# A change to a kernel

A Trainium2 kernel in raw Bass. Each change is traced through the code before it is run; then its result is given, and at the end why.

## The inputs

From the reference program:

~~~python
D_MODEL = 1024
BATCH = 1
SEQ = 256
DEPTH = 2
N_A = DEPTH // 2
N_B = DEPTH - N_A
HEAD_DIM = 64
CHUNK = 128
N_SG = 12
SG_WIDTH = N_SG * HEAD_DIM
DIL_PAIRS = ((128, 1), (512, 4), (2048, 16))
HEADS_PER_DIL = 4
N_DIL_HEADS = HEADS_PER_DIL * len(DIL_PAIRS)
DIL_Q_WIDTH = N_DIL_HEADS * HEAD_DIM
DIL_OUT_WIDTH = HEADS_PER_DIL * HEAD_DIM
N_MEM = 256
MEM_HEADS = 4
MEM_WIDTH = MEM_HEADS * HEAD_DIM
N_EXPERTS = 16
N_EXPERT_GROUPS = 4
EXPERTS_PER_GROUP = N_EXPERTS // N_EXPERT_GROUPS
TOP_K = 2
D_EXPERT = 1024
MOE_BLOCK = 128
ALPHA = (2 * DEPTH) ** 0.25
BETA = (8 * DEPTH) ** -0.25
LN_EPS = 1e-5
ATT_SCALE = 1.0 / math.sqrt(HEAD_DIM)
RET_HEADS = 8
RET_DK = 64
RET_DV = 128
RET_CHUNK = 128
RET_THETA = 10000.0
DSA_HEADS = 8
DSA_DIM = 64
ROT_DIM = DSA_DIM // 4
ROPE_THETA = 500000.0
IDX_HEADS = 4
IDX_DIM = 64
TOPK_MAX = 256
Q_BLOCK = 128
RWKV_HEADS = 8
RWKV_DIM = 64
DECAY_LORA = 64
AAA_LORA = 64
GATE_LORA = 128
RWKV_GN_EPS = 64e-5
D_FF = 2816
RMS_EPS = 1e-6
def setup_inputs(seed=0):
    out = dict(first_inputs(seed))
    for name, value in second_inputs(seed + 1).items():
        if name != "x":
            out[name + "_2"] = value
    return out
def setup_inputs(seed=0):
    import zlib
    import numpy as np
    out = dict(_drawn_inputs(seed))
    spreads = {}
    factors = {'sg_ln_g': 7.659,
     'sg_ln_b': 3.231,
     'norm_ffa_2': 2.7,
     'rwkv_w2_2': 8.0,
     'rwkv_a0_2': 2.848,
     'rwkv_k_k_2': 26.378,
     'rwkv_k_a_2': 5.21,
     'rwkv_ln_w_2': 16.819,
     'rwkv_ln_b_2': 23.986,
     'norm_ffb_2': 4.198,
     'norm_final_2': 22.842}
    for name, (base, spread) in spreads.items():
        noise = np.random.default_rng([zlib.crc32(name.encode()), seed]).standard_normal(out[name].shape)
        drawn = base * np.exp(spread * noise) if base else spread * noise
        out[name] = __import__('jax').numpy.asarray(drawn.astype(out[name].dtype))
    for name, factor in factors.items():
        out[name] = (out[name] * factor).astype(out[name].dtype)
    return out
~~~

## The kernel

This version passes the check below. Parts that the changes do not touch are left out, as marked.

~~~python
from contextlib import ExitStack
import math
import numpy as np
import concourse.bass as bass
from concourse import mybir
F32 = mybir.dt.float32
F32R = mybir.dt.float32r
I32 = mybir.dt.int32
ALU = mybir.AluOpType
ACT = mybir.ActivationFunctionType
AX = mybir.AxisListType
P = 128
# ... lines 13 to 17 left out
HD = 64
SG = 768
N_SG = SG // HD
DIL_HEADS, DIL_OUT = 12, 4
DILATIONS = (1, 4, 16)
DIL_WINDOW = 128
MEM_HEADS, MEM_W = 4, 256
# ... lines 25 to 29 left out
DH = 8
# ... lines 31 to 45 left out
BANKS = 4
BLK = 256
# ... lines 48 to 51 left out
RW_CHUNKS = 14
# ... lines 53 to 151 left out
def build(nc, a, out, regions=("A", "moe0", "B", "moe1", "two"), layers_two=LAYERS):
    (c1_at, _), (c2_at, _) = constants()
    NC = max(max(v[1] for v in c1_at.values()), max(v[1] for v in c2_at.values()))
    with ExitStack() as ctx:
# ... lines 156 to 166 left out
        XT, XH = sb_twice("x_chan", [P, KC, SEQ])
# ... lines 168 to 206 left out
        SEMS = {r: stage_semaphores("_" + r, slots) for r, slots in RING_OF.items()}
        s_full, s_free, s_slot, s_acc_full, s_acc_free, s_used, s_v2p, s_a2p, s_v2a, s_a2v = SEMS["A"]
# ... lines 209 to 227 left out
        class Engine:
# ... lines 229 to 298 left out
            def skip(self, k=1):
                self.pieces.n += k
# ... lines 301 to 306 left out
            def read_out(self, n):
                return self.pieces.value(n // BANKS + 2)
# ... lines 309 to 358 left out
        class Stream(Engine):
# ... lines 360 to 383 left out
            def blocks(self, w, lo, hi):
                for c in range(lo, hi, BLK):
                    self.load(w[:, c:min(c + BLK, hi)], KC, min(BLK, hi - c))
# ... lines 387 to 393 left out
        class Relay(Engine):
            def freed(self, jobs=1, pieces=1):
                for _ in range(pieces):
                    b, r = self.pieces.take()
                self.e.wait_ge(s_full[b], self.pieces.value(r + 1))
                self.jobs.n += jobs
                self.e.sem_inc(s_used, jobs)
# ... lines 401 to 448 left out
        QT, KT, VV = lay(6, SEQ), lay(6, SEQ), lay(T, SG)
# ... lines 450 to 490 left out
        pe, v, s, g, sp = (Tensor(nc.tensor, "pe"), Lanes(nc.vector, "v"), Lanes(nc.scalar, "s"),
                           Relay(nc.gpsimd, "g"), Stream(nc.sync, "sp"))
# ... lines 493 to 532 left out
        def chunk_ready(entry, k):
            if k % 2 == 0:
                pe.e.wait_ge(s_free[(entry + k // 2) % BANKS], pe.read_out(entry + k // 2))
# ... lines 536 to 545 left out
        def v_scores(heads, probs, bias=None, settle=True):
# ... lines 547 to 565 left out
            elif settle:
                for n in range(v.pieces.n - len(heads), v.pieces.n):
                    v.e.wait_ge(s_free[(n) % BANKS], v.read_out(n))
# ... lines 569 to 594 left out
        def pe_values(heads, probs, val, out_head, first, final, bank0=4):
# ... lines 596 to 601 left out
            def values(h, i, n):
                pe.e.wait_ge(s_free[(n) % BANKS], pe.read_out(n))
# ... lines 604 to 681 left out
        MV = [MV0, H[:, 1, 0:T * MEM_W].rearrange("p (a b) -> p a b", b=MEM_W)]
# ... lines 683 to 685 left out
        def mem_v(l):
            return lambda h, jt: MV[l][:, jt, h * HD:(h + 1) * HD]
        MH = list(range(MEM_HEADS))
        def copy_piece(en, dst):
            b = en.take()
            en.e.wait_ge(s_full[b], en.filled())
            if en is s:
                nc.scalar.activation(dst, heads2(b), ACT.Copy).then_inc(s_free[b], 1)
            else:
                nc.vector.tensor_copy(dst, heads2(b)).then_inc(s_free[b], 1)
# ... lines 696 to 743 left out
        def pe_a():
# ... lines 745 to 747 left out
            mem, x = (MEM_H, MEM_L), (XH, X_L)
            pe_chan(mem, 0)
# ... lines 750 to 754 left out
            pe.e.wait_ge(s_free[done % BANKS], pe.read_out(done))
            for i in range(2 * SG // BLK):
# ... lines 757 to 769 left out
            pe_chan(x)
            q_piece = pe.pieces.n - 1
            pe_chan(mem)
            pe.e.wait_ge(s_v2p, pe.c["v2p"].next())
            for i in range(3):
                b = pe.take()
                pe.e.wait_ge(s_free[b], pe.emptied())
                for j in range(4):
                    h = i * 4 + j
                    last = pe.mm(ps[:, b, j * P:(j + 1) * P], SWT[:, h, :],
                                 UG[:, :, SG + h * HD:SG + (h + 1) * HD], start=True, stop=True)
                last.then_inc(s_full[b], 1)
            pe.e.wait_ge(s_free[(q_piece) % BANKS], pe.read_out(q_piece))
# ... lines 783 to 787 left out
            for n in range(3):
                pe.e.wait_ge(s_free[(pe.pieces.n - 1 - n) % BANKS], pe.read_out(pe.pieces.n - 1 - n))
# ... lines 790 to 793 left out
            for n in (pe.pieces.n - 2, pe.pieces.n - 1):
                pe.e.wait_ge(s_free[n % BANKS], pe.read_out(n))
        def s_a():
# ... lines 797 to 799 left out
            s_part_high()
            s_high(MEM_H, None)
            s_part_high()
            s_part_high()
            copy_piece(s, MK[0])
            s_high(XH, None, 6)
            s_load_gb(a["sg_ln_g"], a["sg_ln_b"], SG)
            s_part_high()
            copy_piece(s, MV[0])
            s_high(XH, None, KC, 6)
            for i in range(2 * SG // BLK):
                s_part_high()
# ... lines 812 to 816 left out
            s_part_high()
            s_root()
            nc.scalar.activation(READY[:, :], EPS[:, :], ACT.Exp)
            copy_piece(s, QM)
            s_part_high()
            copy_piece(s, MK[1])
            s_part_high()
            s.skip(3)
            s_scores(MH, PRB)
            copy_piece(s, MV[1])
# ... lines 827 to 829 left out
            s_part_high()
            s_root_table()
            s_part_high()
            s.skip(5)
        def v_a():
            v_gb_free()
            v_part_low()
            v_low(MEM_L, MEM_H, None)
            v_part_low()
            v_part_low()
            v.skip()
            v_low(X_L, XH, None, 6)
            v_part_low()
            v.skip()
            v_low(X_L, XH, None, KC, 6)
            for _ in range(2):
                v_part_low()
# ... lines 847 to 857 left out
            v_part_low()
# ... lines 859 to 864 left out
            for _ in range(4):
                v_part_low()
            v.skip(3)
            v.e.wait_ge(s_load["gb"], 32)
            v_norm(UG[:, :, SG:2 * SG], SG, LN_EPS, GB[:, 0, 0:SG], GB[:, 1, 0:SG])[-1].then_inc(s_v2p, 1)
            v_part_low()
            v.skip(2)
            for i in range(3):
                b = v.take()
                v.e.wait_ge(s_full[b], v.filled())
                for j in range(4):
                    h = i * 4 + j
                    u = UG[:, :, h * HD:(h + 1) * HD]
                    last = nc.vector.scalar_tensor_tensor(
                        u, ps[:, b, j * P:(j + 1) * P].rearrange("p (c d) -> p c d", d=HD),
# ... lines 880 to 889 left out
            v_part_low()
# ... lines 891 to 896 left out
            v_residual_and_stats(lambda i: i < 2 and v_part_low())
        def g_a():
            g.skip(4)
            g.freed()
            g.skip(3)
            g.freed()
            g.skip(1)
            for _ in range(2):
                g.freed()
            g.skip(2)
            g.freed()
            g.skip(2)
            for _ in range(5):
                g.freed()
            g.skip(3 + 4)
            g.freed()
            g.skip(4 + 3)
            for _ in range(3):
                g.freed()
            g.freed(1, 2)
        def sp_a():
            sp.blocks(a["w_mem_k"][0], 0, MEM_W)
            sp.e.wait_ge(s_load["mem"], 16)
            sp.blocks(a["w_mem_v"][0], 0, MEM_W)
            sp.blocks(a["w_in_a"], 0, (RAW - 2) * BLK)
# ... lines 922 to 929 left out
            sp.blocks(a["w_in_a"], (RAW - 2) * BLK, 2 * SG + MEM_W)
            sp.blocks(a["w_mem_k"][1], 0, MEM_W)
# ... lines 932 to 938 stand in the diff
            for _ in range(2):
                banks.append(pe.take())
# ... lines 941 to 952 left out
        def pe_value_pair(p, turned, out, val, probs):
            for n in turned:
                pe.e.wait_ge(s_free[n % BANKS], pe.read_out(n))
# ... lines 956 to 959 left out
        def pe_b():
            pe.stage("B")
            pe_params()
# ... lines 963 to 980 stand in the diff
                if p % 2 == 0:
                    done = v_pieces[p // 2]
                    pe.e.wait_ge(s_free[done % BANKS], pe.read_out(done))
                return pe_value_pair(p, turned,
                                     lambda h: ps[rows_of(h), 4 + h // DIL_OUT, h % DIL_OUT // 2 * SEQ:(h % DIL_OUT // 2 + 1) * SEQ],
                                     lambda h, jt: VV[:, jt, h * HD:(h + 1) * HD], PTR4)
            score(0)
            pe_tok(x)
            v_pieces = [pe.pieces.n - 1]
            score(1)
            pe.e.wait_ge(s_acc_free, pe.c["accf"].next())
            for p in range(DIL_HEADS // 2):
                turned = [pe_turned(DIL_P[:, h % 4]) for h in (2 * p, 2 * p + 1)]
# ... lines 994 to 1004 stand in the diff
            for d in range(3):
                b = pe.take()
                pe.e.wait_ge(s_free[b], pe.emptied())
                for o in range(DIL_OUT):
                    h = d * DIL_OUT + o
                    for t in range(T):
                        last = pe.mm(ps[rows_of(o), b, o // 2 * SEQ + t * P:o // 2 * SEQ + (t + 1) * P],
                                     DIL_FACTOR[:, t, h:h + 1].broadcast_to([P, HD]), ident, start=True, stop=True)
# ... lines 1013 to 1033 left out
            for n in (pe.pieces.n - 2, pe.pieces.n - 1):
                pe.e.wait_ge(s_free[n % BANKS], pe.read_out(n))
        def s_b():
# ... lines 1037 to 1040 left out
            s_part_high()
            gain, bias = norm_col("ln2_g", 0), norm_col("ln2_b", 0)
            for c in range(0, KC, 2):
                b = s.take()
                s.e.wait_ge(s_full[b], s.filled())
                for j in range(2):
                    last = nc.scalar.activation(XH[:, c + j, :], ps[:, b, j * SEQ:(j + 1) * SEQ], ACT.Identity,
                                                scale=gain[:, c + j:c + j + 1], bias=bias[:, c + j:c + j + 1])
                last.then_inc(s_a2v, 1)
            nc.scalar.activation(READY[:, :], EPS[:, :], ACT.Exp)
            s_part_high()
            s_part_high()
# ... lines 1053 to 1060 stand in the diff
            s_part_high()
            copy_piece(s, KT[:, 0:2])
            s_scores(MH[:2], PRB)
# ... lines 1064 to 1071 stand in the diff
                for t in range(T):
                    last = nc.scalar.activation(DIL_P[:, h % 4, t, :], SBUFF[:, h % 2, t, :], ACT.Exp, bias=NMX[:, h, t:t + 1],
                                                accum_out=LSUM[:, h, t:t + 1])
# ... lines 1075 to 1080 stand in the diff
                for h in (2 * p, 2 * p + 1):
                    if h + 2 < DIL_HEADS:
                        exponential(h + 2)
# ... lines 1084 to 1096 stand in the diff
            nc.scalar.activation(LW[:, :, :], LSE[:, :, :], ACT.Exp).then_inc(s_a2v, 1)
            s_values(MH[:2])
            for d in range(3):
# ... lines 1100 to 1105 left out
        def v_b():
# ... lines 1107 to 1110 left out
            v_part_low()
            gain, bias = norm_col("ln2_g", 0), norm_col("ln2_b", 0)
            for i in range(KC // 2):
                b = v.take()
                v.e.wait_ge(s_a2v, v.c["a2v"].next())
                for j in range(2):
                    c = 2 * i + j
                    nc.vector.scalar_tensor_tensor(B_Y[i][:, j, :], ps[:, b, j * SEQ:(j + 1) * SEQ], gain[:, c:c + 1],
                                                   f32(XH[:, c, :]), ALU.mult, ALU.subtract)
# ... lines 1120 to 1124 left out
            v_part_low()
            v_part_low()
# ... lines 1127 to 1133 left out
            v_part_low()
            biases(range(0, 6))
# ... lines 1136 to 1150 stand in the diff
            def softmax_head(h):
                b = v.take()
                v.e.wait_ge(s_full[b], v.filled())
                if h >= 2:
                    v.e.wait_ge(s_exp, v.c["exp"].next())
                nc.vector.scalar_tensor_tensor(SBUFF[:, h % 2], heads2(b), SCALE, DIL_BIAS[h],
                                               ALU.mult, ALU.add).then_inc(s_free[b], 1)
                v.sync()
                nc.vector.tensor_reduce(MX[:, h, :], SBUFF[:, h % 2], AX.X, ALU.max)
                v.sync()
                nc.vector.tensor_scalar(NMX[:, h, :], MX[:, h, :], -1.0, None, ALU.mult).then_inc(s_v2a, 1)
            softmax_head(0)
            softmax_head(1)
# ... lines 1164 to 1178 stand in the diff
            nc.vector.tensor_tensor(LSE[:, :, :], LSE[:, :, :], MX[:, 0:12, :], ALU.add)
            v.sync()
# ... lines 1181 to 1204 left out
            for d in range(3):
                b = v.take()
                v.e.wait_ge(s_free[b], v.read_out(v.pieces.n - 1))
# ... lines 1208 to 1222 left out
                                    ALU.subtract).then_inc(s_acc_free, 1)
            v_residual_and_stats()
# ... lines 1225 to 1250 stand in the diff
            en.e.wait_ge(s_nb, en.c["nb"].next())
            more = en.e.value_load(NPASS[0:1, 0:1], min_val=0, max_val=SEQ // CAP - 1)
# ... lines 1253 to 1258 left out
        def pe_moe(l):
# ... lines 1260 to 1288 left out
            def two_pieces():
                opened = [pe.take() for _ in range(2)]
# ... lines 1291 to 1293 left out
            def step(j, opened, act, first=None):
                rows = []
                for e in range(2):
                    if first is None:
                        slot = pe.job()
                        pe.e.wait_ge(s_slot[slot], pe.landed())
                        rows.append(EXPERT_ROWS[slot])
                    else:
                        pe.e.wait_ge(s_first[first + e], 16 * (l + 1))
                        rows.append(FIRST_ROWS[first + e])
# ... lines 1304 to 1323 left out
            def read(piece):
                pe.e.wait_ge(s_free[piece % BANKS], pe.read_out(piece))
# ... lines 1326 to 1340 left out
            def down(last):
# ... lines 1342 to 1345 left out
                for i in range(2):
                    read(up_piece + i)
                    pe.transposes([(jj * P, pair_rows(HG, i * 4 + jj), P, P) for jj in range(4)])
                    turned.append(pe.pieces.n - 1)
                if not last:
                    gathered.append(gather(1))
# ... lines 1352 to 1414 left out
        def v_moe(l):
# ... lines 1416 to 1523 left out
            def pair(i, last):
# ... lines 1525 to 1532 left out
                for half in range(2):
# ... lines 1534 to 1536 left out
                    v.e.wait_ge(s_free[gate % BANKS], v.read_out(gate))
# ... lines 1538 to 1556 left out
        def g_moe(l):
            g.stage(f"moe{l}")
            g.skip(6 + 2)
            def steps_done(n):
                for _ in range(n):
# ... lines 1562 to 1564 left out
            def down(last):
                g.skip(4 if last else 6)
                steps_done(3)
                g.freed(2, 2)
            def gate_and_up():
                steps_done(6)
                g.freed(2, 2)
                g.freed(2, 2)
# ... lines 1573 to 1640 left out
        XLM = lay(KC, SEQ, of=W_parts)
# ... lines 1642 to 1692 left out
        def s_part_high(in_h=False):
            sl = s.job()
            buf, before = s.high(in_h)
            s.e.wait_ge(s_slot[sl], s.landed())
            if before:
                s.e.wait_ge(s_used, RAW + before)
            nc.scalar.activation(HIGH[buf], ring[:, sl, :], ACT.Copy).then_inc(s_hi, 1)
        def v_part_low(in_h=False):
            sl = v.job()
            buf, _ = v.high(in_h)
            v.e.wait_ge(s_hi, v.c["hi"].next())
            nc.vector.tensor_tensor(ring_parts[:, sl, :], ring[:, sl, :], f32(HIGH[buf]), ALU.subtract).then_inc(s_split, 1)
        def pe_parts(n, in_h=False):
            pe.e.wait_ge(s_split, pe.c["split"].next())
            sl = pe.job()
            buf, _ = pe.high(in_h)
            return [x.rearrange("p (k n) -> p k n", n=n) for x in (HIGH[buf], ring_parts[:, sl, :])]
        whole_after = {31: 1, 33: 1}
        def s_ahead(*loads):
            for m in loads:
                s_part_high()
                s.other_jobs(whole_after.get(m, 0))
        def v_ahead(*loads):
            for m in loads:
                v_part_low()
                v.other_jobs(whole_after.get(m, 0))
# ... lines 1719 to 1722 left out
        def pe_tok(act, entry=None, first_inc=None, late=None):
# ... lines 1724 to 1726 left out
            for t in range(T):
                for k in range(KC):
                    if entry is not None and t == 0:
                        chunk_ready(entry, k)
                    if late is not None and t == 0 and k == KC - 2:
                        pe.e.wait_ge(s_free[late % BANKS], pe.read_out(late))
# ... lines 1733 to 1745 left out
        def pe_chan(act, entry=None):
            w = pe_parts(BLK)
            b = pe.take()
            pe.e.wait_ge(s_free[b], pe.emptied())
            for j in range(2):
                for k in range(KC):
                    if entry is not None and j == 0:
                        chunk_ready(entry, k)
                    last = products(ps[:, b, j * SEQ:(j + 1) * SEQ], [x[:, k, j * P:(j + 1) * P] for x in w],
                                    [x[:, k, :] for x in act], k == 0, k == KC - 1)
            last.then_inc(s_full[b], 1)
# ... lines 1757 to 1857 left out
        def v_ffn(gain, ahead=None):
# ... lines 1859 to 1861 left out
            for i in range(FF_STEPS):
                for _ in range(ff_jobs(i + 1)):
                    v_part_low(n % 4 == 3)
# ... lines 1865 to 1867 left out
                for j in range(2):
                    b = v.take()
                    banks.append((b, v.filled()))
# ... lines 1871 to 1879 left out
                for j, (b, _) in enumerate(banks):
# ... lines 1881 to 1897 left out
        def g_ffn():
            g.skip(4)
            for i in range(FF_STEPS):
                g.freed(2, 2 if i else 3)
# ... lines 1902 to 1948 left out
        def pe_merge_retention():
            for n in range(4):
                pe_tok((XH, XLM))
                pe_tok((YTH, YTL))
        def s_merge_retention():
            for n in range(4):
                s_ahead(18 + 2 * n, 19 + 2 * n)
                if n >= 2:
                    s.e.wait_ge(s_free[(s.pieces.n - 3) % BANKS], s.read_out(s.pieces.n - 3))
# ... lines 1958 to 1961 left out
        def v_merge_retention(n):
# ... lines 1963 to 1965 left out
            v.e.wait_ge(s_free[(v.pieces.n - 2) % BANKS], v.read_out(v.pieces.n - 2))
            nc.vector.tensor_tensor(H[:, :, gate_cols(n)], GATEB[:, n % 2], heads2(b), ALU.mult).then_inc(s_free[b], 1)
        def g_merge_retention():
            for n in range(4):
                g.freed()
                g.freed()
        sparse_slot = {}
        def pe_merge_sparse(n):
            pe_tok((XH, XLM))
# ... lines 1975 to 1986 left out
        def v_merge_sparse(n):
# ... lines 1988 to 1990 left out
            v.e.wait_ge(s_free[(v.pieces.n - 2) % BANKS], v.read_out(v.pieces.n - 2))
            v_add_gated(n, b, GATES_S[n], MTMPS[:, :, :])
            v.sync()
        def g_merge_sparse(n):
            if n % 2:
                g.freed(2, 2)
            else:
                g.freed()
# ... lines 1999 to 2013 left out
        def s_merge_rwkv():
# ... lines 2015 to 2019 left out
            s_ahead(39, 40)
        def v_merge_rwkv():
            v.e.wait_ge(s_a2v, v.c["a2v"].next())
            v.e.sem_inc(s_acc_free, 1)
            for n in range(4):
                if n == 1:
                    v_ahead(39)
# ... lines 2027 to 2030 left out
        def g_merge_rwkv():
            for _ in range(4):
# ... lines 2033 to 2035 left out
            g.freed(1, 2)
            g.freed(1, 2)
# ... lines 2038 to 2049 left out
        def sp_merge_rwkv(w, l):
            p = of_layer("p_rwkv_2", l)
            sp.blocks(w, GATE + 2 * D, GATE + 3 * D)
            for n in (0, 2):
                sp.load(p[:, n * BLK:(n + 2) * BLK], 4, 2 * BLK)
        def pe_retention(entry):
            for n in range(12):
                pe_tok((XH, XLM), None if n else entry)
            pe.e.wait_ge(s_v2p, pe.c["v2p"].next())
            pe.to_channels(RQKT, KC)
            for n in range(4):
                pe.e.wait_ge(s_free[(pe.pieces.n - 1 - n) % BANKS], pe.read_out(pe.pieces.n - 1 - n))
# ... lines 2062 to 2069 left out
            for h0 in range(0, RH, 2):
                b = pe.take()
                pe.e.wait_ge(s_free[b], pe.emptied())
                for h in (h0, h0 + 1):
                    pe.e.wait_ge(s_free[(num[h]) % BANKS], pe.read_out(num[h]))
# ... lines 2075 to 2084 left out
            for _ in range(4):
                pe_tok((XH, XLM))
            pe.e.wait_ge(s_v2p, pe.c["v2p"].next())
            pe.to_channels(RO, KC)
        def s_retention():
            s_ahead(2, 3, 4, 5)
            s.skip(4)
            for n in range(4):
                s_ahead(6 + n)
                copy_piece(s, RVT[:, :, n * BLK:(n + 1) * BLK])
            for n in range(4):
                s_ahead(10 + n)
# ... lines 2097 to 2100 left out
            s_ahead(14)
# ... lines 2102 to 2110 left out
            s_ahead(15, 16, 17)
            s.skip(4)
            s_high(YTH, None)
        def v_sparse_projected():
            v_ahead(15)
            for n in range(2):
                copy_piece(v, DT[:, :, n * BLK:(n + 1) * BLK])
            v_ahead(16, 17)
# ... lines 2119 to 2134 left out
            hv = DT.rearrange("p t (h d) -> p t h d", d=HD)
# ... lines 2136 to 2143 left out
        def v_retention():
            cos, sin = (tab(c2_at, f"ret_{x}", 32).unsqueeze(2).broadcast_to([P, T, 4, 32]) for x in ("cos", "sin"))
            for n in range(4):
                v_ahead(2 + n)
                b = v.take()
                v.e.wait_ge(s_full[b], v.filled())
                x = ps[:, b, :].rearrange("p (t h d) -> p t h d", t=T, d=HD)
                o = RQKT[:, :, n * BLK:(n + 1) * BLK].rearrange("p t (h d) -> p t h d", d=HD)
# ... lines 2152 to 2162 left out
            v_ahead(*range(6, 14))
# ... lines 2164 to 2178 left out
            v_ahead(14)
            v.e.wait_ge(s_free[(v.pieces.n - 1) % BANKS], v.read_out(v.pieces.n - 1))
# ... lines 2181 to 2194 left out
        def g_retention():
            for _ in range(12):
                g.freed()
            g.skip(4 + 12)
            for _ in range(4):
                g.freed()
            g.skip(4)
        DHS = list(range(DH))
        dkey = lambda h: DCT[rows_of(h), 4, :]
        def pe_sparse():
            pe.e.wait_ge(s_v2p, pe.c["v2p"].next())
            pe.to_channels(DT, KC)
            for n in range(4):
                pe.e.wait_ge(s_free[(pe.pieces.n - 1 - n) % BANKS], pe.read_out(pe.pieces.n - 1 - n))
            pe_scores(range(IH), lambda h: DCT[rows_of(h), 5 + h // 2, :], lambda h: DCT[rows_of(h), 7, :])
            pe_merge_retention()
            def score(p):
                pe_score_pair(p, lambda h: DCT[rows_of(h), h // 2, :], dkey)
# ... lines 2213 to 2216 left out
            score(0)
            pe_chan((XH, XLM))
            score(1)
            pe.e.wait_ge(s_acc_free, pe.c["accf"].next())
            for p in range(DH // 2):
                turned = [pe_turned(DPRB[:, h]) for h in (2 * p, 2 * p + 1)]
# ... lines 2223 to 2228 stand in the diff
            pe_to_heads(RCP_TOK)
        def s_sparse():
# ... lines 2231 to 2233 left out
            s_ahead(26)
            s.skip(5)
            def exponential(h):
                s.e.wait_ge(s_v2a, s.c["v2a"].next())
                for t in range(T):
                    last = nc.scalar.activation(DPRB[:, h, t, :], DSB[:, h % 2, t, :], ACT.Exp, bias=NMX[:, h, t:t + 1],
                                                accum_out=LSUM[:, h, t:t + 1])
# ... lines 2241 to 2246 stand in the diff
                        exponential(h + 2)
# ... lines 2248 to 2253 stand in the diff
        def v_sparse():
            BUF["scores"], BUF["ptr"] = DSB, DPTR
            copy_channels(v, 1, DCT, KC)
            for h in range(IH):
                b = v.take()
                v.e.wait_ge(s_full[b], v.filled())
                nc.vector.tensor_scalar(RL[:, :, :], heads2(b), HD ** -0.5, 0.0, ALU.mult, ALU.max).then_inc(s_free[b], 1)
# ... lines 2261 to 2272 left out
            for i in range(TOPK // 8):
# ... lines 2274 to 2280 left out
                v_ahead(18 + i)
# ... lines 2282 to 2289 left out
            def softmax_head(h):
                b = v.take()
                v.e.wait_ge(s_full[b], v.filled())
                if h >= 2:
                    v.e.wait_ge(s_exp, v.c["exp"].next())
                nc.vector.scalar_tensor_tensor(DSB[:, h % 2], heads2(b), SCALE, MASK[:, :, :],
                                               ALU.mult, ALU.add).then_inc(s_free[b], 1)
                v.sync()
                nc.vector.tensor_reduce(MX[:, h, :], DSB[:, h % 2], AX.X, ALU.max)
                v.sync()
# ... lines 2300 to 2314 stand in the diff
            for i in range(2):
                b = v.take()
# ... lines 2317 to 2323 left out
        def g_sparse():
            g.skip(4 + IH)
# ... lines 2326 to 2332 stand in the diff
        ones2 = tab(c2_at, "ones")
        def pe_headsum(src, n_chunks=4):
# ... lines 2335 to 2339 left out
        def pe_headsum_of_tokens(src):
# ... lines 2341 to 2343 left out
            for t in range(T):
                for c in range(4):
                    last = pe.mm(ps[:, b, t * RH + 2 * c:t * RH + 2 * c + 2], src[:, c, t * P:(t + 1) * P],
                                 head_sum[:, 0:P:HD], start=True, stop=True)
            last.then_inc(s_full[b], 1)
        def pe_to_heads(src):
            pe.e.wait_ge(s_v2p, pe.c["v2p"].next())
            for c in range(0, 4, 2):
                b = pe.take()
                pe.e.wait_ge(s_free[b], pe.emptied())
                for j in range(2):
                    for t in range(T):
                        for h in (2 * (c + j), 2 * (c + j) + 1):
                            last = pe.mm(ps[rows_of(h), b, j * SEQ + t * P:j * SEQ + (t + 1) * P],
                                         src[:, t, h:h + 1].broadcast_to([P, HD]), ident, start=True, stop=True)
# ... lines 2359 to 2371 left out
        def pe_rwkv():
            gates_done = [0, None]
            def gate_products(count):
                for i in range(gates_done[0], gates_done[0] + count):
# ... lines 2376 to 2380 left out
                    last = products(ps[:, 4 + n, t * BLK:(t + 1) * BLK], [x[:, k, t * P:(t + 1) * P] for x in (XH, XLM)],
                                    [x[:, k, :] for x in gates_done[1]], k == 0, k == KC - 1)
# ... lines 2383 to 2389 stand in the diff
            pe_headsum_of_tokens(TMP)
            pe.e.wait_ge(s_load["lora"], pe.c["l_lora"].next(3))
# ... lines 2392 to 2412 left out
            pe.e.wait_ge(s_free[(pe.pieces.n - 6) % BANKS], pe.read_out(pe.pieces.n - 6))
            pe.e.wait_ge(s_free[(pe.pieces.n - 5) % BANKS], pe.read_out(pe.pieces.n - 5))
# ... lines 2415 to 2454 left out
            def settled(k=2):
                for n in range(k):
                    pe.e.wait_ge(s_free[(pe.pieces.n - 1 - n) % BANKS], pe.read_out(pe.pieces.n - 1 - n))
# ... lines 2458 to 2462 left out
            for lv in range(1, n_levels):
                pe.e.wait_ge(s_v2p, pe.c["v2p"].next())
                y_at = {}
                for i in (0, WH):
                    if x_at[i] % BANKS != pe.pieces.n % BANKS:
                        pe.e.wait_ge(s_free[x_at[i] % BANKS], pe.read_out(x_at[i]))
                    y_at[i] = product(AM, XM, i)
                for i in (0, WH):
                    pe.e.wait_ge(s_free[y_at[i] % BANKS], pe.read_out(y_at[i]))
# ... lines 2472 to 2475 left out
            for t in range(T):
                b = pe.take()
                pe.e.wait_ge(s_free[b], pe.emptied())
                for h in range(WH):
                    for n in range(2):
                        Q = chunk_rows(n)
                        last = pe.mm(ps[Q, b, h * HD:(h + 1) * HD], MT[Q, h * 2 + t, 2 * CH:3 * CH],
                                     TOK[2][Q, t, h * HD:(h + 1) * HD], start=True, stop=True)
                last.then_inc(s_full[b], 1)
            for n in range(2):
# ... lines 2486 to 2488 left out
                for h in range(WH):
                    for t in range(T):
                        at = (h // 2 * T + t) * CH
                        last = pe.mm(ps[rows_of(h), b, at:at + CH], TOK[2][Q, t, h * HD:(h + 1) * HD],
# ... lines 2493 to 2495 left out
            for n in range(N_CH):
# ... lines 2497 to 2499 left out
                if n:
                    for odd in range(2):
                        b = pe.take()
                        pe.e.wait_ge(s_free[b], pe.emptied())
                        for h in range(odd, WH, 2):
                            last = pe.mm(ps[Q, b, h // 2 * HD:(h // 2 + 1) * HD], AR[rows_of(h), 0, h // 2, tok],
# ... lines 2506 to 2515 left out
                    pe.e.wait_ge(s_free[(pe.pieces.n - 3) % BANKS], pe.read_out(pe.pieces.n - 3))
                    pe.e.wait_ge(s_free[(pe.pieces.n - 2) % BANKS], pe.read_out(pe.pieces.n - 2))
                b = pe.take()
                pe.e.wait_ge(s_free[b], pe.emptied())
                for h in range(WH):
                    last = pe.mm(ps[Q, b, h * HD:(h + 1) * HD], MT[Q, h * 2 + t, 0:CH],
                                 NGT[Q, t, h * HD:(h + 1) * HD], start=True, stop=True)
# ... lines 2523 to 2525 left out
                if n < N_CH - 1:
                    b = pe.take()
                    pe.e.wait_ge(s_free[b], pe.emptied())
                    for h in range(WH):
                        hs = slice(h * HD, (h + 1) * HD)
                        o = ps[rows_of(h), b, h // 2 * HD:(h // 2 + 1) * HD]
# ... lines 2532 to 2536 left out
                for h in range(WH):
                    c = h // 2
                    last = pe.mm(ps[rows_of(h), b, c * CH:(c + 1) * CH], UT[Q, t, h * HD:(h + 1) * HD],
# ... lines 2540 to 2549 left out
            gate_products(4)
            pe_to_heads(RSS)
# ... lines 2552 to 2559 stand in the diff
            s_merge_sparse(0)
            s_ahead(34)
# ... lines 2562 to 2589 left out
            s_ahead(35)
            s.skip(2)
            s_merge_sparse(2)
            s_ahead(36)
            s_merge_sparse(3)
            s_ahead(37)
# ... lines 2596 to 2619 left out
            for n in range(N_CH):
# ... lines 2621 to 2626 left out
                if n == 0:
                    s_ahead(38)
            s.skip(5)
            s_part_high()
# ... lines 2631 to 2635 left out
            s_part_high()
        def v_shifted_channels(c):
            dst = [WR_[:, c] for c in range(4)] + [WK_[:, c] for c in range(4)] + [VCM[:, c] for c in range(4)] \
                + [LR[:, 0], LR[:, 1]]
            mu = pv("rwkv_mu")
            b = v.take()
            v.e.wait_ge(s_full[b], v.filled())
            for j in range(2):
                nc.vector.tensor_scalar(dst[c + j], ps[:, b, j * SEQ:(j + 1) * SEQ], OMMU[:, c + j:c + j + 1],
                                        None, ALU.mult)
            v.sync()
            for j in range(2):
                x = dst[c + j][:, 1:SEQ]
                last = nc.vector.scalar_tensor_tensor(x, ps[:, b, j * SEQ:(j + 1) * SEQ - 1],
# ... lines 2650 to 2656 stand in the diff
            nc.vector.nop().then_inc(s_v2a, 1)
            for c in range(4):
                nc.vector.tensor_scalar(KKN[:, c], WK_[:, c], pv("rwkv_k_k")[:, c:c + 1], None, ALU.mult)
            v.sync()
            nc.vector.tensor_tensor(TMP[:, :, :], KKN[:, :, :], KKN[:, :, :], ALU.mult).then_inc(s_v2p, 1)
            v_ahead(33)
            v_merge_sparse(0)
            v_ahead(34)
# ... lines 2665 to 2668 left out
            for n in (rates, rates + 1):
                v.e.wait_ge(s_free[n % BANKS], v.read_out(n))
# ... lines 2671 to 2699 left out
            v_ahead(35)
# ... lines 2701 to 2732 left out
            for lv in range(1, n_levels):
# ... lines 2734 to 2747 left out
                if lv in (1, 3):
                    v_ahead(36 + lv // 2)
# ... lines 2750 to 2755 left out
            for n in range(N_CH):
                Q = slice((n % 2) * CH, (n % 2) * CH + CH)
                if n:
                    x = NGT[Q, n // 2, :].rearrange("p (c o d) -> p c o d", o=2, d=HD)
                    for odd in range(2):
                        b = v.take()
                        v.e.wait_ge(s_full[b], v.filled())
                        nc.vector.tensor_tensor(
                            x[:, :, odd, :], x[:, :, odd, :],
                            ps[Q, b, 0:4 * HD].rearrange("p (c d) -> p c d", d=HD), ALU.subtract).then_inc(s_free[b], 1)
# ... lines 2766 to 2768 left out
                if n == 2:
                    v_ahead(38)
# ... lines 2771 to 2778 left out
                if n < N_CH - 1:
                    b = v.take()
                    v.e.wait_ge(s_full[b], v.filled())
                    st = ps[:, b, 0:4 * HD].rearrange("p (c n) -> p c n", n=HD)
                    pcs = PC[:, :, n:n + 1].broadcast_to([P, 4, HD])
# ... lines 2784 to 2795 left out
            for c in range(0, 4, 2):
# ... lines 2797 to 2799 left out
                nc.vector.scalar_tensor_tensor(x, ps[:, b, :], -1.0 / HD, x, ALU.mult, ALU.add).then_inc(s_free[b], 1)
            v.sync()
            nc.vector.tensor_tensor(TMP[:, :, :], YO[:, :, :], YO[:, :, :], ALU.mult).then_inc(s_v2p, 1)
            v_rates_of_tokens(1.0 / HD, GN_EPS, ALU.mult, ALU.add)
            v_reciprocal_of_rates()
            v_part_low()
# ... lines 2806 to 2818 left out
            for c in (0, 2):
                v.e.wait_ge(s_a2v, v.c["a2v"].next())
                nc.vector.tensor_tensor(YOL[:, c:c + 2, :], YO[:, c:c + 2, :], f32(YOH[:, c:c + 2, :]),
# ... lines 2822 to 2828 stand in the diff
            g_merge_sparse(1)
            g.skip(2)
# ... lines 2831 to 2834 left out
        def pe_two():
            pe.stage("two")
            for l in range(layers_two):
# ... lines 2838 to 2850 left out
                for n in range(4):
                    pe_tok((XH, XLM), None if n else entry)
                pe_ffn()
        def s_two():
# ... lines 2855 to 2857 left out
            for l in range(layers_two):
                if l == 0:
                    s_ffn_early()
                s_ffn(pv("norm_ffa"), lambda: s_ahead(0, 1))
# ... lines 2862 to 2866 left out
                s_high(XH, pv("norm_mix"))
# ... lines 2868 to 2871 left out
                s_high(XH, None)
                s_ahead(41, 42)
# ... lines 2874 to 2878 left out
        def v_two():
# ... lines 2880 to 2893 left out
            for l in range(layers_two):
                if l == 0:
                    v_ffn_early()
                v_ffn(pv("norm_ffa"), lambda: v_ahead(0, 1))
                v_rms()
                v_low(XLM, XH, pv("norm_mix"))
# ... lines 2900 to 2904 left out
                v_low(XLM, XH, None)
                v_ahead(40, 41)
                v_residual(1, 1.0)
                v_ahead(42)
# ... lines 2909 to 2925 left out
        def g_two():
            g.stage("two")
            for l in range(layers_two):
# ... lines 2929 to 2935 left out
                for _ in range(4):
                    g.freed()
                g_ffn()
        def sp_two():
            sp.stage("two")
            for l in range(layers_two):
                w = of_layer("w_in_2", l)
                sp_ffn("ffa_w_in_2", "ffa_w_out_2", l)
                sp.blocks(w, RQ, DKI + BLK)
                sp_merge_retention(w, l)
                sp.blocks(w, RW, GATE)
                sp_merge_sparse(w, l)
                sp_merge_rwkv(w, l)
                sp.blocks(of_layer("w_out_2", l), 0, D)
# ... lines 2950 to 2965 left out
        def _(e):
            program(pe, "pe")
        @block.vector
        def _(e):
# ... lines 2970 to 2979 left out
        def _(e):
            program(s, "s")
        @block.gpsimd
        def _(e):
# ... lines 2984 to 2988 left out
        def _(e):
# ... lines 2990 to 2994 left out
_INS = ["x", "mem", "w_in_a", "w_out_a", "sg_ln_g", "sg_ln_b", "sg_w", "sg_b", "w_in_b", "w_out_b",
        "w_k_shared", "w_v_shared", "w_mem_k", "w_mem_v", "ln1_g", "ln1_b", "ln2_g", "ln2_b",
# ... lines 2997 to 3001 left out
_ONE_LEADING = ("x", "mem", "w_in_a", "w_out_a", "sg_ln_g", "sg_ln_b", "sg_w", "sg_b", "w_in_b", "w_out_b")
def kernel(**inputs):
# ... lines 3004 to 3006 left out
    (_, tables1), (_, tables2) = constants()
    arrays, args = {}, {}
    for name in _INS + ["tables1", "tables2"]:
# ... lines 3010 to 3013 left out
        else:
# ... lines 3015 to 3017 left out
            if name == "rwkv_r_k_2":
                x = x.reshape(LAYERS, WH * HD)
# ... lines 3020 to 3025 left out
~~~

## The check

Each version is built for the chip and then run in the instruction-level simulator with its race detector on. The run must end, and the outputs must be finite and agree with the reference within bounds. A version can fail by a data race, a semaphore race, a deadlock, NaN or inf, wrong values, a read of memory that it has not written, or a refusal by the build. The simulator fills memory that was never written with NaN and refuses most reads of bytes that still belong to an earlier tile.

## Change 1, to the kernel above

~~~diff
--- before.py
+++ after.py
@@ -932,7 +932,6 @@
             sp.blocks(a["w_mem_v"][1], 0, MEM_W)
             sp.blocks(a["w_out_a"], 0, D)
         slopes = [float(2.0 ** (-8.0 * (h + 1) / DIL_HEADS)) for h in range(DIL_HEADS)]
-        v_block_at = {1: 1, 2: 2}
         PTR4 = view(9728, 4, T, SEQ)
         def pe_score_pair(p, q, k):
             banks = []
@@ -963,18 +962,15 @@
             entry = pe_turn_tokens(X)
             x = (XH, B_X_L)
             pe_chan(x, entry)
-            for _ in range(4):
+            for _ in range(3):
                 pe_chan(x)
             q_piece = pe.pieces.n - 2
             pe.e.wait_ge(s_free[q_piece % BANKS], pe.read_out(q_piece))
             pe_scores(MH[:2], mem_q, mem_k(1))
             pe_chan(x)
-            k_pieces = [pe.pieces.n - 1]
+            k_piece = pe.pieces.n - 1
             pe_scores(MH[2:], mem_q, mem_k(1))
-            pe_chan(x)
-            k_pieces.append(pe.pieces.n - 1)
-            for n in k_pieces:
-                pe.e.wait_ge(s_free[n % BANKS], pe.read_out(n))
+            pe.e.wait_ge(s_free[k_piece % BANKS], pe.read_out(k_piece))
             def score(p):
                 pe_score_pair(p, lambda h: QT[rows_of(h), h // 2, :], lambda h: KT[rows_of(h), h // 2, :])
             def values(p, turned):
@@ -994,11 +990,16 @@
                 if p:
                     values(p - 1, held)
                 held = turned
-                if 2 * p + 4 < DIL_HEADS:
-                    score(p + 2)
-                if p in v_block_at:
+                if p in (0, 1):
+                    pe_chan(x)
+                    k_piece = pe.pieces.n - 1
+                if p in (2, 4):
                     pe_tok(x)
                     v_pieces.append(pe.pieces.n - 1)
+                if 2 * p + 4 < DIL_HEADS:
+                    if p == 2:
+                        pe.e.wait_ge(s_free[k_piece % BANKS], pe.read_out(k_piece))
+                    score(p + 2)
             values(DIL_HEADS // 2 - 1, held).then_inc(s_acc_full, 1)
             pe_values(MH[:2], PRB, mem_v(1), lambda h: h, False, False, 7)
             pe.e.wait_ge(s_factors, 1)
@@ -1053,8 +1054,6 @@
             copy_piece(s, QT[:, 0:2])
             s_part_high()
             copy_piece(s, QT[:, 2:4])
-            s_part_high()
-            copy_piece(s, QT[:, 4:6])
             s_load_gb(a["ln1_g"][1], a["ln1_b"][1], D)
             s_part_high()
             copy_piece(s, QM)
@@ -1064,8 +1063,6 @@
             s_part_high()
             copy_piece(s, KT[:, 2:4])
             s_scores(MH[2:], PRB)
-            s_part_high()
-            copy_piece(s, KT[:, 4:6])
             s.skip(2)
             def exponential(h):
                 s.e.wait_ge(s_v2a, s.c["v2a"].next())
@@ -1075,6 +1072,7 @@
                 last.then_inc(s_exp, 1)
             exponential(0)
             exponential(1)
+            s_part_high()
             copy_piece(s, VV[:, :, 0:BLK])
             s.skip(2)
             for p in range(DIL_HEADS // 2):
@@ -1084,13 +1082,13 @@
                     b = s.take()
                     s.e.wait_ge(s_full[b], s.filled())
                     nc.scalar.activation(PTR4[:, h % 4], heads2(b), ACT.Copy).then_inc(s_free[b], 1)
+                if p < 3:
+                    s_part_high()
+                    copy_piece(s, (QT[:, 4:6], KT[:, 4:6], VV[:, :, BLK:2 * BLK])[p])
+                if p == 4:
+                    copy_piece(s, VV[:, :, 2 * BLK:3 * BLK])
                 if 2 * p + 4 < DIL_HEADS:
                     s.skip(2)
-                if p in v_block_at:
-                    i = v_block_at[p]
-                    for _ in range(2 if i == 1 else 1):
-                        s_part_high()
-                    copy_piece(s, VV[:, :, i * BLK:(i + 1) * BLK])
             s.e.wait_ge(s_v2a, s.c["v2a"].next())
             nc.scalar.activation(LSE[:, :, :], LSUM[:, :, :], ACT.Ln).then_inc(s_a2v, 1)
             s.e.wait_ge(s_v2a, s.c["v2a"].next())
@@ -1136,15 +1134,12 @@
             v_part_low()
             biases(range(6, DIL_HEADS))
             v_part_low()
-            v.skip(5)
+            v.skip(4)
             v_scores(MH[:2], PRB, settle=False)
             v_part_low()
             v.skip()
             v_scores(MH[2:], PRB, settle=False)
             settled = v.pieces.n - 1
-            v_part_low()
-            v.skip()
-            v_part_low()
             v.e.wait_ge(s_free[settled % BANKS], v.read_out(settled))
             nc.vector.reciprocal(RCP[:, 0:4, :], LSUM[:, 0:4, :])
             v_normalise(MH, PRB, RCP)
@@ -1164,15 +1159,13 @@
             v.skip()
             softmax_head(2)
             softmax_head(3)
+            v_part_low()
             for p in range(DIL_HEADS // 2):
-                v.skip(2)
+                v.skip(2 if p in (3, 5) else 3)
                 if 2 * p + 4 < DIL_HEADS:
                     softmax_head(2 * p + 4)
                     softmax_head(2 * p + 5)
-                if p in v_block_at:
-                    v.skip()
-                    for _ in range(2 if v_block_at[p] == 1 else 1):
-                        v_part_low()
+                    v_part_low()
             v.e.wait_ge(s_exp, v.c["exp"].next(2))
             nc.vector.nop().then_inc(s_v2a, 1)
             v.e.wait_ge(s_a2v, v.c["a2v"].next())
@@ -1225,26 +1218,31 @@
         def g_b():
             g.stage("B")
             g.skip(5)
-            for _ in range(5):
-                g.freed()
-            for _ in range(2):
-                g.skip(2)
+            for _ in range(4):
                 g.freed()
             g.skip(2)
             g.freed()
+            g.skip(2 + 2)
+            g.freed()
             g.skip(2)
             for p in range(DIL_HEADS // 2):
-                g.skip(4 if 2 * p + 4 < DIL_HEADS else 2)
-                if p in v_block_at:
+                g.skip(2)
+                if p not in (3, 5):
                     g.freed()
+                if 2 * p + 4 < DIL_HEADS:
+                    g.skip(2)
             g.skip(2 + 3 + 2)
             g.freed(1, 2)
             g.freed(1, 3)
         def sp_b():
             sp.stage("B")
-            sp.blocks(a["w_in_b"], 0, DIL_HEADS * HD + MEM_W)
-            sp.blocks(a["w_k_shared"], 0, SG)
-            sp.blocks(a["w_v_shared"], 0, SG)
+            sp.blocks(a["w_in_b"], 0, 2 * BLK)
+            sp.blocks(a["w_in_b"], DIL_HEADS * HD, DIL_HEADS * HD + MEM_W)
+            sp.blocks(a["w_k_shared"], 0, 2 * BLK)
+            sp.blocks(a["w_v_shared"], 0, BLK)
+            sp.blocks(a["w_in_b"], 2 * BLK, 3 * BLK)
+            sp.blocks(a["w_k_shared"], 2 * BLK, 3 * BLK)
+            sp.blocks(a["w_v_shared"], BLK, 3 * BLK)
             for c in (0, 512):
                 sp.load(a["w_out_b"][:, c:c + 512], 4, 512)
         def later_pairs(en):
@@ -2223,6 +2221,8 @@
                 if p:
                     values(p - 1, held)
                 held = turned
+                if p in (0, 2):
+                    pe_chan((XH, XLM))
                 if 2 * p + 4 < DH:
                     score(p + 2)
             values(DH // 2 - 1, held).then_inc(s_acc_full, 1)
@@ -2241,6 +2241,7 @@
                 last.then_inc(s_exp, 1)
             exponential(0)
             exponential(1)
+            s_ahead(27)
             for p in range(DH // 2):
                 for h in (2 * p, 2 * p + 1):
                     if h + 2 < DH:
@@ -2248,6 +2249,10 @@
                     b = s.take()
                     s.e.wait_ge(s_full[b], s.filled())
                     nc.scalar.activation(DPTR[:, h % 4], heads2(b), ACT.Copy).then_inc(s_free[b], 1)
+                if p == 1:
+                    s_ahead(28)
+                if p in (0, 2):
+                    s.skip()
                 if 2 * p + 4 < DH:
                     s.skip(2)
             s.skip(2)
@@ -2300,15 +2305,22 @@
                 nc.vector.tensor_scalar(NMX[:, h, :], MX[:, h, :], -1.0, None, ALU.mult).then_inc(s_v2a, 1)
             softmax_head(0)
             softmax_head(1)
+            v_ahead(26)
             v_shifted_channels(0)
             softmax_head(2)
             softmax_head(3)
-            for p in range(2, DH // 2):
-                v.skip(2)
-                softmax_head(2 * p)
-                softmax_head(2 * p + 1)
-            v_ahead(26)
-            v.skip(4)
+            v.skip(2)
+            v_shifted_channels(2)
+            softmax_head(4)
+            softmax_head(5)
+            v_ahead(27)
+            v.skip(2)
+            softmax_head(6)
+            softmax_head(7)
+            v_ahead(28)
+            v.skip(2)
+            v_shifted_channels(4)
+            v.skip(2)
             v.e.wait_ge(s_exp, v.c["exp"].next(2))
             nc.vector.reciprocal(RCP_TOK.rearrange("p t h -> p h t"), LSUM[:, 0:DH, :]).then_inc(s_v2p, 1)
             v.e.wait_ge(s_acc_full, v.c["acc"].next())
@@ -2326,7 +2338,11 @@
             g_merge_retention()
             g.skip(2)
             g.freed()
-            g.skip(2 * DH - 2 + 2)
+            g.skip(2 + 2)
+            g.freed()
+            g.skip(4 * 2)
+            g.freed()
+            g.skip(2 + 2)
             g.c["acc"].n += 1
         masks, cumulate = tab(c2_at, "chunk_masks"), tab(c2_at, "cumulate")
         head_sum = tab(c2_at, "headsum")
@@ -2383,7 +2399,7 @@
                     if i % (T * KC) == T * KC - 1:
                         last.then_inc(s_gates, 1)
                 gates_done[0] += count
-            for _ in range(RW_CHUNKS // 2 - 1):
+            for _ in range(RW_CHUNKS // 2 - 3):
                 pe_chan((XH, XLM))
             pe.e.wait_ge(s_acc_free, pe.c["accf"].peek())
             pe_merge_sparse(0)
@@ -2552,8 +2568,8 @@
             gate_products(18)
             pe.e.wait_ge(s_v2p, pe.c["v2p"].next())
         def s_rwkv():
-            s.skip(6)
-            s_ahead(*range(27, 34))
+            s.skip(4)
+            s_ahead(*range(29, 34))
             s.e.wait_ge(s_v2a, s.c["v2a"].next())
             nc.scalar.activation(LR[0:64, 0, :], LR[0:64, 0, :], ACT.Tanh)
             nc.scalar.activation(LR[:, 1, :], LR[:, 1, :], ACT.Sigmoid).then_inc(s_a2p, 1)
@@ -2650,7 +2666,7 @@
                                                       mu[:, c + j:c + j + 1], x, ALU.mult, ALU.add)
             last.then_inc(s_free[b], 1)
         def v_rwkv():
-            for c in range(2, RW_CHUNKS, 2):
+            for c in range(6, RW_CHUNKS, 2):
                 v_ahead(26 + c // 2)
                 v_shifted_channels(c)
             v.sync()
@@ -2822,7 +2838,7 @@
                                         ALU.subtract).then_inc(s_v2p, 1)
             v_part_low()
         def g_rwkv():
-            for _ in range(6):
+            for _ in range(4):
                 g.freed()
             g_merge_sparse(0)
             g.skip(1 + 6 + 4 + 2)
~~~

### Trace

1. Hunks in diff order.
   - `v_block_at` is deleted.
   - `pe_b`: three plain `pe_chan` instead of four; one `k_piece` wait. The QT 4:6 and KT 4:6 products move to p = 0, 1, and V blocks 1, 2 move to p = 2, 4.
   - `s_b`: the early QT 4:6 and KT 4:6 copies go, each with its `s_part_high()`. One `s_part_high()` is added before `VV[:, :, 0:BLK]`, and the loop's `s_part_high` and copies are rewritten.
   - `v_b`: `skip(5)` becomes `skip(4)`; two `v_part_low()` go. One is added after `softmax_head(3)`, and the loop's are rewritten.
   - `g_b`: skip and freed counts. `sp_b`: order of the weight loads.
   - `pe_sparse`, `s_sparse`, `v_sparse`, `g_sparse`, and the four `rwkv` functions: two `pe_chan` products, loads 27 and 28, and channels 2 and 4 move into the sparse loop.
   Objects touched: the four ring banks with `s_full`/`s_free`, ring slots with `s_slot`/`s_used`, `s_hi`/`s_split`, and QT, KT, VV, WR_, WK_.

2. PE pieces in B. `g.skip(5)` gives 0 for parameters and 1-4 for the turn. The channel products are then 5 (QT 0:2), 6 (QT 2:4), 7 (QM), 8 (KT 0:2). `q_piece = pe.pieces.n - 2` is 9 - 2 = 7, QM, as needed. Memory scores are 9, 10; KT 2:4 is 11, so `k_piece` = 11; scores 12, 13; `score(0)` 14, 15; `pe_tok` 16; `score(1)` 17, 18.
   Loop:
   - p=0: turned 19, 20; chan 21; scores 22, 23.
   - p=1: 24, 25; chan 26; 27, 28.
   - p=2: 29, 30; tok 31; 32, 33.
   - p=3: 34, 35; 36, 37.
   - p=4: 38, 39; tok 40.
   - p=5: 41, 42.

3. Are QT 4:6 and KT 4:6 ready when first read? `score(p)` reads index `h // 2` = p, so index 4 is first read by `score(4)`, issued at p = 2. Before it, `pe.e.wait_ge(s_free[k_piece % BANKS], ...)` names piece 26, the KT 4:6 copy. ScalarE copies QT 4:6 (p=0) ahead of KT 4:6 (p=1), and the Trainium skill's TensorE page gives ACT a strict FIFO queue. `score(2)` and `score(3)` read indices 2 and 3, copied from pieces 6 and 11. These reads are covered.

4. Are the V blocks ready? Values of pair 2 wait on `v_pieces[1]` = 31 and pair 4 on `v_pieces[2]` = 40; both are appended in an earlier trip than the values that use them (p=3 and p=5). Closed by `done = v_pieces[p // 2]`.

5. Do the other engines count the same pieces?
   - V: skip 5-8, scores 9, 10, skip 11, scores 12, 13, heads 14, 15, skip 16, heads 17, 18. Then `3` covers 19-21, heads 22, 23; 24-26; 27, 28; 29-31; 32, 33; at p=3 `2` covers 34, 35; 36, 37; 38-40; 41, 42.
   - S: copies 16, skips 17, 18, copies 19, 20 and then 21, skips 22, 23, and so on to 38, 39 and 40.
   - g: frees 5-8, 11, 16, 21, 26, 31, 40 (p not 3 or 5).
   All agree with step 2.

6. Load order: QT0, QT1, QM, KT0, KT1, V0, QT2, KT2, V1, V2 is exactly the order of PE products 5, 6, 7, 8, 11, 16, 21, 26, 31, 40. Two `w_out_b` loads follow, so `sp_b` makes 12 jobs, as before.

7. Does ScalarE split all 12? Each `s_part_high()` takes one job and increments `s_hi` once.
   - Before the change: line 1041, lines 1051-1052, 1054, 1056, 1059, 1061, 1064, 1067 make 9. The loop adds 2 at p=1 and 1 at p=2. Total 12, the load count.
   - After: 1056 and 1067 go, leaving 7. One before `VV[:, :, 0:BLK]` makes 8. `if p < 3: s_part_high()` runs at p = 0, 1, 2, giving 9, 10, 11. `if p == 4:` only copies VV. Total 11.

8. Does VectorE expect 11 or 12?
   - Before: lines 1111, 1125, 1126, 1134, 1136, 1138, 1141 make 7, the two removed make 9, and the loop's 2 + 1 make 12.
   - After: 7, plus the one after `softmax_head(3)` makes 8, and the one inside `if 2 * p + 4 < DIL_HEADS:` runs at p = 0, 1, 2, 3: 9, 10, 11, 12.
   S lost five and gained four; V lost five and gained five. Could an omitted line in `s_b` hold a spare high? The unchanged visible counts already equal the 12 loads on both sides, so a thirteenth would wait for a slot `sp_b` never fills.

9. Consequence. At p = 3, after heads 10 and 11, V executes `v.e.wait_ge(s_hi, v.c["hi"].next())` for its twelfth split, while `s_hi` has received eleven in this stage. Could ScalarE reach a later increment, say in the next stage? At p=4 S takes `exponential(10)` and `(11)`, both already released by V, and copies piece 40; at p=5 it copies 41 and 42 and leaves the loop. Its next line is `s.e.wait_ge(s_v2a, s.c["v2a"].next())` before the Ln. Twelve of those increments come from the heads and were consumed by the twelve exponentials. The thirteenth is V's `nc.vector.nop().then_inc(s_v2a, 1)`, placed after V's loop. V cannot leave trip 3 and S cannot pass the Ln, so each waits on the other.

10. Can another engine release them? `s_hi` is raised only by ScalarE's activation in `s_part_high`. PE finishes its values and then waits at `pe.e.wait_ge(s_factors, 1)`, which depends on work after V's loop as the dataflow reads; in any case PE raises neither `s_hi` nor `s_v2a` in the printed lines.

11. Sparse stage, briefly. V takes heads 0, 1, channel 0, heads 2, 3, skip 2, channel 2, heads 4, 5, skip 2, heads 6, 7, skip 2, channel 4, skip 2. This matches PE's extra `pe_chan` at p = 0 and 2. Loads 26, 27, 28 are split on both sides, then 29-33 on S, and `c = 6` starts V at 26 + 3 = 29. Aliases between WR_/WK_ and the sparse buffers lie in omitted lines; that stage comes after B anyway.

12. Weighing: the piece, bank and load orders agree, but the high/low split count in B is 11 against 12. That shortfall holds on every schedule and stops VectorE at p = 3 and ScalarE at the Ln. A deadlock in stage B is the forecast.

Verdict before the run: it deadlocks (chance of passing: 4 in 100).

### Result

The version deadlocked.

~~~text
DeadlockException: Deadlock detected!
simulate(): machine quiescent with 34 timeline(s) still parked — deadlock:
  core 0 I-16279: parked on SemWait { wait: SyncWait { sync_type: semaphore, id: 217, ant_name: Some("high_parts"), wait_mode: sem_ge_imm, wait_value: Some(27), wait_reg: None }, receive_overhead_ns: 7 }
  core 0 I-19349: parked on SemWait { wait: SyncWait { sync_type: semaphore, id: 165, ant_name: Some("vector_to_scalar_B"), wait_mode: sem_ge_imm, wait_value: Some(20), wait_reg: None }, receive_overhead_ns: 8 }
[cut]
~~~

## Trying a fix

Steps 7 to 9 found this fault. The message's `high_parts` wait for 27 is VectorE's twelfth split of stage B, and its `vector_to_scalar_B` wait for 20 is ScalarE's before the `Ln`. A repair must supply the missing `s_part_high()` in `s_b` before either wait.

~~~diff
--- before.py
+++ after.py
@@ -1083,6 +1083,7 @@
                     s.e.wait_ge(s_full[b], s.filled())
                     nc.scalar.activation(PTR4[:, h % 4], heads2(b), ACT.Copy).then_inc(s_free[b], 1)
+                if p < 4:
+                    s_part_high()
                 if p < 3:
-                    s_part_high()
                     copy_piece(s, (QT[:, 4:6], KT[:, 4:6], VV[:, :, BLK:2 * BLK])[p])
                 if p == 4:
~~~

ScalarE now splits 8 loads before the loop and 4 in trips 0 to 3, which matches the 12 of `v_b` and `sp_b`. The twelfth split follows the copy of piece 31, so it keeps the earlier lead of two loads over the copies. It needs nothing that VectorE does after its own wait. What remains is a fault that the deadlock hid, such as an overlap of `WR_` or `WK_` with live sparse buffers in lines left out. The printed counts there agree, so a pass is likely. Chance of passing: 87 in 100.

The patched version passed the check.

The run confirms that the twelfth call ends the deadlock and that no second fault lay behind it in this check; the patched version was not run on a chip. The patch cures the fault: it supplies the missing split and adds no wait beyond the call's own. It gives up no part of the change. The overlap that the forecast feared lies in left-out lines, and the check reported none there.

## Why change 1 failed

Each `s_part_high()` raises `s_hi` once and each `v_part_low()` waits for one more, so the calls on both engines have to match the loads of the stage that are split. The rule comes from the code. Before the change, both engines made 12 calls for 12 loads. A chip would hang too (not run); the Trainium skill's page on debugging hangs lists unsatisfiable semaphore waits as a cause.

The trace in hindsight. The forecast was right, by the real cause. Steps 7, 8 and 9 decided it, and they hold. Step 2 took the first five piece numbers from `g.skip(5)`, since the parameter and turn code is left out. Step 8 reasoned about unprinted lines in `s_b`, and step 10 about what precedes `s_factors`. Step 10 likely places the PE too far on: `pe_values(MH[:2], ...)` stands before the `s_factors` wait, and its `values` waits for pieces to be read out, which seems to be the work of ScalarE's `s_values(MH[:2])`, placed after the Ln; the deadlock is the same. The result settles the doubt of step 8: no unseen call supplies the twelfth high part. Step 11 left the sparse-stage aliases open; the patched version differs from the failing one only in the `s_b` loop, so its passing check covers that stage.

To carry over. When a change moves paired calls in and out of loops on several engines, count the calls per engine over all trips and compare them with each other and with the number of loads.
